# A change to a kernel

A Trainium2 kernel in Tile. Each change is traced through the code before it is run; then its result is given, and at the end why.

## The inputs

From the reference program:

~~~python
D_MODEL = 1024
BATCH = 1
SEQ = 1024
DEPTH = 1
GRID_W = 64
CTX_LEN = 256
HEAD_DIM = 64
N_Q_HEADS = 8
N_KV_HEADS = 2
GROUP = N_Q_HEADS // N_KV_HEADS
WINDOW = 128
BLOCK = 128
ROPE_THETA = 10000.0
N_FOURIER_GROUPS = 4
FOURIER_GROUP_CH = 128
FOURIER_W = N_FOURIER_GROUPS * FOURIER_GROUP_CH
Q_W = N_Q_HEADS * HEAD_DIM
KV_W = N_KV_HEADS * HEAD_DIM
IN_W = Q_W + 2 * KV_W + FOURIER_W + 2 * D_MODEL
D_FF = 2816
CONV_WIDTH = 3
EPS = 1e-6
NEG = -1e30
kernel_name = "hybrid_swa_fnet_convffn_dit_block"
_drawn_inputs = setup_inputs
def setup_inputs(seed: int = 0) -> dict:
    key = jax.random.key(seed)
    ks = jax.random.split(key, 19)
    f32 = jnp.float32
    D = D_MODEL
    def nrm(k, shape, s):
        return jax.random.normal(k, shape, f32) * s
    return {
        'x': nrm(ks[0], (BATCH, SEQ, D), 1.0),
        'c': nrm(ks[1], (BATCH, D), 1.0),
        'ctx': nrm(ks[2], (BATCH, CTX_LEN, D), 1.0),
        'c_ctx': nrm(ks[3], (D,), 1.0),
        'w_mod': nrm(ks[4], (DEPTH, D, 6 * D), 0.5 * D ** -0.5),
        'b_mod': nrm(ks[5], (DEPTH, 6 * D), 0.01),
        'g_pre1': 1.0 + nrm(ks[6], (DEPTH, D), 0.05),
        'g_post1': 1.0 + nrm(ks[7], (DEPTH, D), 0.05),
        'g_pre2': 1.0 + nrm(ks[8], (DEPTH, D), 0.05),
        'g_post2': 1.0 + nrm(ks[9], (DEPTH, D), 0.05),
        'w_in': nrm(ks[10], (DEPTH, D, IN_W), D ** -0.5),
        'sink': nrm(ks[11], (DEPTH, N_Q_HEADS), 0.5),
        'w_pa': nrm(ks[12], (DEPTH, Q_W, D), Q_W ** -0.5),
        'w_pf': nrm(ks[13], (DEPTH, FOURIER_W, D), FOURIER_W ** -0.5),
        'w_out': nrm(ks[14], (DEPTH, D, D), D ** -0.5),
        'w_up': nrm(ks[15], (DEPTH, D, 2 * D_FF), D ** -0.5),
        'conv_w': nrm(ks[16], (DEPTH, CONV_WIDTH, D_FF), CONV_WIDTH ** -0.5),
        'conv_b': nrm(ks[17], (DEPTH, D_FF), 0.01),
        'w_down': nrm(ks[18], (DEPTH, D_FF, D), D_FF ** -0.5),
    }
def setup_inputs(seed=0):
    import zlib
    import numpy as np
    out = dict(_drawn_inputs(seed))
    spreads = {}
    factors = {'b_mod': 3.678,
     'g_pre1': 3.364,
     'g_post1': 3.702,
     'g_pre2': 2.998,
     'g_post2': 3.798,
     'sink': 64.0,
     'conv_b': 28.297}
    for name, (base, spread) in spreads.items():
        noise = np.random.default_rng([zlib.crc32(name.encode()), seed]).standard_normal(out[name].shape)
        drawn = base * np.exp(spread * noise) if base else spread * noise
        out[name] = __import__('jax').numpy.asarray(drawn.astype(out[name].dtype))
    for name, factor in factors.items():
        out[name] = (out[name] * factor).astype(out[name].dtype)
    return out
~~~

## The kernel

This version passes the check below. Parts that the changes do not touch are left out, as marked.

~~~python
import math
from contextlib import ExitStack
import numpy as np
import concourse.bass as bass
import concourse.tile as tile
from concourse import mybir
from concourse._compat import with_exitstack
F = mybir.dt.float32
R = mybir.dt.float32r
AF = mybir.ActivationFunctionType
ALU = mybir.AluOpType
AX = mybir.AxisListType
P = 128
D = 1024
S = 1024
L = 256
NT = S // P
KT = D // P
NH, NKV, HD, GRP = 8, 2, 64, 4
FF = 2816
NF = FF // P
EPS = 1e-6
SCALE = HD ** -0.5
Q0, K0, V0, F0, GA0, GF0 = 0, 512, 640, 768, 1280, 2304
NEG = -1e30
VC, VCC, VG1, VG2, VSH1, VSC1, VSH2, VSC2, VCB, VCW = 0, 8, 16, 24, 32, 40, 48, 56, 64, 86
VROWS = VCW + 3 * NF
def fbits(ap):
    return ap.bitcast(F)
@with_exitstack
def block_kernel(ctx: ExitStack, tc: tile.TileContext, t: dict, out: bass.AP, dbg: dict):
    nc = tc.nc
    PSUM = bass.MemoryType.PSUM
    def pool(name, bufs=1, side=None, space=None):
        kw = {}
        if side:
            kw["side"] = side
        if space:
            kw["space"] = space
        return tc.alloc_tile_pool(name=name, bufs=bufs, reuse_waits="tile", **kw) if space != bass.MemoryType.DRAM else tc.alloc_tile_pool(name=name, bufs=bufs, space=space)
# ... lines 41 to 43 left out
    def dscr(name, shape, dtype=F):
        return dram.tile(shape, dtype, tag=name, name=name)
    def s(name, dtype=F):
        return spool.tile([P, 512], dtype, tag="s", name=name, bufs=40)
    load = nc.sync.dma_start
    store = nc.sync.dma_start
    copy = nc.scalar.copy
    def tt(out, a, b, op, eng=None):
        return (eng or nc.vector).tensor_tensor(out=out, in0=a, in1=b, op=op)
    def add(out, a, b, eng=None):
        return tt(out, a, b, ALU.add, eng)
    def sub(out, a, b, eng=None):
        return tt(out, a, b, ALU.subtract, eng)
    def mul(out, a, b, eng=None):
        return tt(out, a, b, ALU.mult, eng)
    def split(hi, lo, src, hi_eng="act"):
        if hi_eng == "act":
            copy(hi, src)
        else:
            nc.vector.tensor_copy(hi, src)
        sub(lo, src, fbits(hi))
    def mm3(ps, a, b, start, stop):
        (ah, al), (bh, bl) = a, b
        nc.tensor.matmul(ps, ah, bh, start=start, stop=False, skip_group_check=True)
        nc.tensor.matmul(ps, ah, bl, start=False, stop=False, skip_group_check=True)
        nc.tensor.matmul(ps, al, bh, start=False, stop=stop, skip_group_check=True)
    ident = const.tile([P, P], F, name="ident")
    load(out=ident, in_=t["ident"])
    ones = const.tile([P, P], F, name="ones")
    nc.vector.memset(ones, 1.0)
    vec = const.tile([P, VROWS], F, name="vec")
    sv = const.tile([P, 16], F, name="sv")
    ax = const.tile([P, 2, KT], F, name="ax")
    sx = const.tile([P, 2, KT], F, name="sx")
    a2 = const.tile([P, KT], F, name="a2")
    s2 = const.tile([P, KT], F, name="s2")
# ... lines 80 to 87 left out
    def tiny(name, n, bufs=4, dtype=F):
        return small.tile([P, n], dtype, tag=f"ty{n}", name=name, bufs=bufs)
    def rstd_of(parts, name):
# ... lines 91 to 97 left out
        n1 = tiny(f"n1{name}", 1, 16)
        nc.vector.scalar_tensor_tensor(out=n1, in0=r, scalar=v, in1=r, op0=ALU.mult, op1=ALU.mult)
        nc.vector.tensor_scalar(out=n1, in0=n1, scalar1=-0.5, scalar2=1.5, op0=ALU.mult, op1=ALU.add)
        r2 = tiny(f"r2{name}", 1, 16)
        mul(r2, r, n1)
        return r2
    def transpose8(xn, psf, name):
        res = []
        for kh in range(2):
            pt = psf(f"pt{name}{kh}")
            for k in range(4):
                nc.tensor.transpose(pt[:, k * P:(k + 1) * P], xn[kh][:, k * P:(k + 1) * P], ident)
            res.append(pt)
        return res
    MOV = {"P1": "B11", "P2": "B21", "P3": "B22", "P4": "T4n", "P5": "T1", "P6": "T2", "P7": "T3"}
    OPS = ("B11", "B21", "T2", "T1", "T3", "T4n", "B22")
    def hb_tiles(hp, ops, n, ta="ha", tb="hb"):
        res = {}
        for o in ops:
            a = [hp.tile([P, 3, 512], R, tag=ta, name=f"{o}a{i}", bufs=n) for i in range(2)]
            b = [hp.tile([P, 1, 512], R, tag=tb, name=f"{o}b{i}", bufs=n) for i in range(2)]
            res[o] = list(zip(a, b))
        return res
    def hb_put(hb, o, c, src):
        src = src.rearrange("p (k n) -> p k n", k=4)
        for i, ks in ((0, slice(0, 3)), (1, slice(3, 4))):
            split(*(x[i][:, :, c * P:(c + 1) * P] for x in hb[o]), src[:, ks, :])
    def moving(hb):
        return {o: [[a[:, 0, :], a[:, 1, :], a[:, 2, :], b[:, 0, :]] for a, b in hb[o]] for o in hb}
    def hb_rest(hb, h, t2):
        for c in range(4):
            sub(t2[c], h[c, 1], t2[c], nc.gpsimd)
            hb_put(hb, "T4n", c, t2[c])
        for c in range(4):
            hb_put(hb, "B22", c, h[c + 4, 1])
    START = [(0, "P1"), (1, "P1"), (0, "P5"), (1, "P5"), (0, "P2"), (1, "P2"), (0, "P6"), (1, "P6"), (0, "P7"), (1, "P7"), (0, "P4"), (0, "P3")]
    STA = {"P1": "A11", "P2": "A12", "P3": "S4", "P4": "A22", "P5": "S1", "P6": "S2", "P7": "S3"}
    BANK = {"P1": "X", "P6": "X", "P7": "X", "P4": "X", "P5": "Y", "P3": "Y", "P2": "Z"}
    FIRST = {"P1", "P5", "P2"}
    def wino_items(n, start=()):
        items = list(start)
        for i in range(n + 1):
            for p in ("P1", "P2", "P4", "P3", "P6", "P5", "P7"):
                j = i - 1 if p in ("P4", "P3") else i
                if 0 <= j < n and (j, p) not in items:
                    items.append((j, p))
        return items
    def wino(pairs, items, psf, hooks):
        st = [dict() for _ in pairs]
        def do_load(j, keys=("A11", "A21", "A12", "A22")):
            ld, _, nm, _, nk = pairs[j]
            for k in keys:
                if k not in st[j]:
                    st[j][k] = s(f"{k}_{nm}")[:, :nk * P]
                    ld(k, st[j][k])
        def do_add(j, o):
# ... lines 154 to 156 left out
            if o == "S1":
                d[o] = s(f"{o}_{nm}")[:, :w]
                add(d[o], d["A21"], d["A22"], nc.gpsimd)
            elif o == "S3":
                d[o] = d["A21"]
                sub(d[o], d["A11"], d["A21"], nc.gpsimd)
            elif o == "S2":
                d[o] = d["A11"]
                sub(d[o], d["S1"], d["A11"], nc.gpsimd)
# ... lines 166 to 168 left out
        def do_conv(j, p):
            if p in st[j]:
                return
            nm, w = pairs[j][2], pairs[j][4] * P
            st[j][p] = (s(f"h{p}_{nm}", R)[:, :w], s(f"l{p}_{nm}", R)[:, :w])
            split(*st[j][p], st[j][STA[p]])
            rest(j)
        def rest(j):
            if "P1" in st[j] and "S3" in st[j]:
                do_add(j, "S2")
                if "P2" in st[j]:
                    do_add(j, "S4")
        def do_mm(j, p):
            d, (_, _, nm, hb, nk) = st[j], pairs[j]
            b = BANK[p]
            if p in FIRST:
                d[b] = psf(f"{b}_{nm}")
            hi, lo = d[p]
            bh, bl = hb[MOV[p]]
            for k in range(nk):
                mm3(d[b], (hi[:, k * P:(k + 1) * P], lo[:, k * P:(k + 1) * P]), (bh[k], bl[k]),
                    p in FIRST and k == 0, k == nk - 1)
        def do_evac(j, p):
            d, ev, nm = st[j], pairs[j][1], pairs[j][2]
            if p in ("P1", "P6", "P7"):
                d["s" + p] = s(f"sn{p}_{nm}")
                copy(d["s" + p], d["X"])
            q = {"P2": (11, "Z", "sP1"), "P3": (12, "Y", "sP6"), "P4": (21, "X", None), "P7": (22, "Y", "sP7")}.get(p)
            return ev(q[0], d[q[1]], d.get(q[2])) if q else None
# ... lines 198 to 200 left out
        def lead(k):
            for ahead, what in ((11, "l"), (5, "a"), (3, "c")):
                if 0 <= k + ahead < m:
                    j, p = items[k + ahead]
                    if what == "c":
                        do_conv(j, p)
                    elif j not in seen[what]:
                        seen[what].add(j)
                        if what == "l":
# ... lines 210 to 214 left out
        def main(k):
            do_mm(*items[k])
            with tc.high_priority(offset=300):
                post[k + 1] = do_evac(*items[k])
            if post.get(k):
                post[k]()
        def run(k0, k1):
            for k in range(k0, k1):
                for h in hooks.get(k, ()):
                    h()
                lead(k)
                if k >= 0:
                    main(k)
            if k1 == m and post.get(m):
                post[m]()
        def mm(k):
            do_mm(*items[k])
        def evac(k):
            post[k + 1] = do_evac(*items[k])
            if post.get(k):
                post[k]()
        return run, lead, main, do_load, do_conv, do_add, mm, evac
    psA = pool("psA", 1, space=PSUM)
    def ps(name):
        return psA.tile([P, 512], F, tag="ps", name=name, bufs=8)
    for r0 in range(0, VROWS, P):
        nr = min(P, VROWS - r0)
        vt = s(f"vt{r0}")
        load(out=vt[:nr, :P], in_=t["vecs"][r0:r0 + nr, :])
        pv = ps(f"pv{r0}")
        nc.tensor.transpose(pv[:, :nr], vt[:nr, :P], ident[:nr, :nr])
        copy(vec[:, r0:r0 + nr], pv[:, :nr])
    nc.scalar.activation(out=sv, in_=vec[:, VC:VC + 16], func=AF.Sigmoid)
    mul(sv, sv, vec[:, VC:VC + 16])
    hbp = pool("hb1", 1, side="right")
    hb = hb_tiles(hbp, ("B11", "T1"), 4, "ga", "gb")
    misc = pool("miscW", 1, side="left")
    x_in = t["x"]
    w_mod = t["w_mod"]
    hraw = {}
    def wm_load(k, c0):
        wm = misc.tile([P, 512], F, tag="wm", name=f"wm{c0}_{k}", bufs=6)
        load(out=wm, in_=w_mod[k * P:(k + 1) * P, c0:c0 + 512])
        return wm
    xs, wms = {}, {}
    junk = misc.tile([P, 512], F, tag="junk", name="junk")
    def x_load(tk):
        xs[tk] = [s(f"x{tk}{i}") for i in range(2)]
        for i in range(2):
            load(out=xs[tk][i], in_=x_in[tk * P:(tk + 1) * P, i * 512:(i + 1) * 512])
    def wm_stage(q):
        for w in range(2):
            for k2 in range(KT // 2):
                i = w * 4 + k2
                if i == 7 and q % 2:
                    a = misc.tile([P, 512], F, tag="wm", name=f"wm{q}", bufs=6)
                elif (q % 2 * 8 + i) % 3 == 0:
                    st_.append(hbp.tile([P, 3, 512], F, tag="ha", name=f"ws{q}{i}", bufs=10))
                    a = st_[-1][:, 0, :]
                else:
                    a = st_[-1][:, (q % 2 * 8 + i) % 3, :]
                wms[q, w, k2] = a.rearrange("p (k c) -> p k c", k=2)
                c0 = w * D + q * 256
                load(out=wms[q, w, k2], in_=w_mod[k2 * 256:(k2 + 1) * 256, c0:c0 + 256].rearrange("(k p) c -> p k c", p=P))
    st_ = []
    def x_square(tk):
        if tk % 2 == 0:
            xss[tk] = tiny(f"ss{tk}", 4, 16)
        ss = xss[tk - tk % 2]
        for i in range(2):
            nc.scalar.activation(out=junk, in_=xs[tk][i], func=AF.Square, accum_out=ss[:, tk % 2 * 2 + i:tk % 2 * 2 + i + 1])
    xss = {}
    def x_scale(tk):
        ss, nm = xss[tk], f"x{tk}"
        v = tiny(f"v{nm}", 2, 8)
        add(v, ss[:, 0:4:2], ss[:, 1:4:2])
        nc.vector.tensor_scalar(out=v, in0=v, scalar1=1.0 / D, scalar2=EPS, op0=ALU.mult, op1=ALU.add)
        sq = tiny(f"sq{nm}", 2, 8)
        nc.scalar.activation(out=sq, in_=v, func=AF.Sqrt)
        r = tiny(f"r{nm}", 2, 8)
        nc.vector.reciprocal(out=r, in_=sq)
        n1 = tiny(f"n1{nm}", 2, 8)
        mul(n1, r, r)
        mul(n1, n1, v)
        nc.vector.tensor_scalar(out=n1, in0=n1, scalar1=-0.5, scalar2=1.5, op0=ALU.mult, op1=ALU.add)
        r2 = tiny(f"r2{nm}", 2, 8)
        mul(r2, r, n1)
        for t_ in range(2):
            xt = xs[tk + t_]
            nc.vector.tensor_scalar_mul(xt[0], xt[0], r2[:, t_:t_ + 1])
            nc.gpsimd.tensor_scalar(out=xt[1], in0=xt[1], scalar1=r2[:, t_:t_ + 1], scalar2=1.0, op0=ALU.mult, op1=ALU.mult)
    def affine(out, src, kh, eng, ks):
        for k in ks:
            a, b = ax[:, 0, kh * 4 + k:kh * 4 + k + 1], sx[:, 0, kh * 4 + k:kh * 4 + k + 1]
            o, i = out[:, k * P:(k + 1) * P], src[:, k * P:(k + 1) * P]
            if eng is None:
                nc.scalar.activation(out=o, in_=i, func=AF.Identity, scale=a, bias=b)
            else:
                eng.tensor_scalar(out=o, in0=i, scalar1=a, scalar2=b, op0=ALU.mult, op1=ALU.add)
    def x_turn(tk):
        pt = transpose8(xs[tk], ps, f"x{tk}")
        hraw[tk, 1] = s(f"hr{tk}1")
        (nc.vector.tensor_copy if tk % 2 else copy)(hraw[tk, 1], pt[1])
        xs[tk] = pt[0]
    def x_first(tk, ks=range(4)):
        if ks[0] == 0:
            hraw[tk, 0] = s(f"hr{tk}0")
        affine(hraw[tk, 0], xs[tk], 0, nc.vector if tk % 2 else None, ks)
    def x_second(tk, ks, eng):
        affine(hraw[tk, 1], hraw[tk, 1], 1, eng, ks)
    modp = {}
    def mod_mm(q):
        acc = ps(f"ad{q}")
        for w in range(2):
            for k in range(KT):
                nc.tensor.matmul(acc[:2, w * 256:(w + 1) * 256], sv[:, k:16:8], wms[q, w, k // 2][:, k % 2, :],
                                 start=k == 0, stop=k == KT - 1)
        modp[q] = acc
    def mod_end(q):
        row = small.tile([2, 512], F, tag="row", name=f"row{q}", bufs=2)
        nc.vector.tensor_copy(row, modp[q][:2, :])
        pm = ps(f"pm{q}")
        for i in range(4):
            nc.tensor.transpose(pm[:, 2 * i:2 * i + 2], row[:, i * P:(i + 1) * P], ident[:2, :2])
        modp[q] = pm
        mod_vec(q, 0)
    def mod_vec(q, c):
        pm = modp[q]
        k0, ks = 2 * q, slice(2 * q, 2 * q + 2)
        add(sx[:, c, ks], pm[:, c:4:2], vec[:, VSH1 + k0:VSH1 + k0 + 2])
        add(ax[:, c, ks], pm[:, 4 + c:8:2], vec[:, VSC1 + k0:VSC1 + k0 + 2])
        nc.vector.scalar_tensor_tensor(out=ax[:, c, ks], in0=ax[:, c, ks], scalar=1.0, in1=vec[:, VG1 + k0:VG1 + k0 + 2],
                                       op0=ALU.add, op1=ALU.mult)
    w_in = t["w_in"]
    ropet = [[misc.tile([P, 512], F, tag=f"rope{i}{h}", name=f"rope{i}{h}") for h in range(2)] for i in range(2)]
    def rope_load():
        for i in range(2):
            for h in range(2):
                load(out=ropet[i][h], in_=t["rope"][i, :, h * 512:(h + 1) * 512])
    SWAP = [(i + 16) % 32 for i in range(32)]
    def w_quads(w, c1, c2):
        def ld(key, q):
            c, kh = (c1, c2)[int(key[1]) - 1], int(key[2]) - 1
            load(out=q.rearrange("p (k c) -> p k c", k=4),
                 in_=w[kh * 512:(kh + 1) * 512, c:c + P].rearrange("(k p) c -> p k c", p=P))
        return ld
    def raw_evac(post, name):
        def ev(q, pst, sn):
            d = s(f"c{q}_{name}")
            if sn is None:
                copy(d, pst)
            else:
                add(d, pst, sn)
            return lambda: post(q // 10 - 1, q % 10 - 1, d)
        return ev
    def rope_split(src, h, name):
        sh = s(f"sh{name}")
        nc.vector.stream_shuffle(sh, src, SWAP)
        mul(sh, sh, ropet[1][h], nc.gpsimd)
        mul(src, src, ropet[0][h])
        add(src, src, sh, nc.gpsimd)
        hi, lo = s(f"rh{name}", R), s(f"rl{name}", R)
        split(hi, lo, src)
        return hi, lo
    def post_kv(m, h, d):
        if m == 0:
            hi, lo = rope_split(d, h, f"k{h}")
            store(out=kh_d[:, h * 512:(h + 1) * 512], in_=fbits(hi))
            store(out=kl_d[:, h * 512:(h + 1) * 512], in_=fbits(lo))
        else:
            store(out=v_d[:, h * 512:(h + 1) * 512], in_=d)
    def post_q(j):
        def post(m, h, d):
            r = (j + m) * P
            hi, lo = rope_split(d, h, f"q{j + m}{h}")
            store(out=qh_d[r:r + P, h * 512:(h + 1) * 512], in_=fbits(hi))
            store(out=ql_d[r:r + P, h * 512:(h + 1) * 512], in_=fbits(lo))
        return post
    def post_g(j):
        def post(m, h, d):
            nc.scalar.activation(out=d, in_=d, func=AF.Sigmoid)
            store(out=(sga_d, sgf_d)[m][j * P:(j + 1) * P, h * 512:(h + 1) * 512], in_=d)
        return post
    ft = {}
    def post_f(j):
        def post(m, h, d):
            ft[j + m, h] = d
        return post
    mov = moving(hb)
    def w_in_pair(c1, c2, post, nm):
        return (w_quads(w_in, c1, c2), raw_evac(post, nm), nm, mov, 4)
    def g_pair(j):
        return w_in_pair(GA0 + j * P, GF0 + j * P, post_g(j), f"g{j}")
    pairs = []
    for j in range(6):
        pairs.append(g_pair(j))
        if j == 1:
            pairs.append(w_in_pair(K0, V0, post_kv, "kv"))
        if j in (2, 4):
            pairs.append(w_in_pair(Q0 + (j - 2) * P, Q0 + (j - 1) * P, post_q(j - 2), f"q{j - 2}"))
    pairs += [w_in_pair(F0 + j * P, F0 + (j + 1) * P, post_f(j), f"f{j}") for j in (0, 2)]
    pairs += [g_pair(j) for j in (6, 7)]
    items = wino_items(len(pairs), START)
    hooks = {}
    def at(k, *fns):
        hooks.setdefault(k, []).extend(fns)
    def gate_rows(i, h):
        def done(acc):
            pg = ps(f"pg{i}{h}")
            nc.tensor.matmul(pg, ones, acc, start=True, stop=True)
            bt, gp = s(f"bt{i}{h}"), s(f"gp{i}{h}")
            load(out=bt, in_=t["rows"][2 * i:2 * i + 1, h * 512:(h + 1) * 512].to_broadcast([P, 512]))
            load(out=gp, in_=t["rows"][2 * i + 1:2 * i + 2, h * 512:(h + 1) * 512].to_broadcast([P, 512]))
            add(bt, pg, bt)
            mul(bt, bt, gp, nc.gpsimd)
            store(out=gt_d[i, :, h * 512:(h + 1) * 512], in_=bt)
        return done
    def col_vec(w, h):
        def done(acc):
            pc = ps(f"pc{w}{h}")
            for k in range(4):
                nc.tensor.matmul(pc[:, k:k + 1], acc[:, k * P:(k + 1) * P], ones[:, 0:1], start=True, stop=True)
            ks = slice(h * 4, h * 4 + 4)
            if w == 0:
                add(s2[:, ks], pc[:, :4], vec[:, VSH2 + h * 4:VSH2 + h * 4 + 4])
            else:
                add(a2[:, ks], pc[:, :4], vec[:, VSC2 + h * 4:VSC2 + h * 4 + 4])
                nc.vector.scalar_tensor_tensor(out=a2[:, ks], in0=a2[:, ks], scalar=1.0, in1=vec[:, VG2 + h * 4:VG2 + h * 4 + 4],
                                               op0=ALU.add, op1=ALU.mult)
        return done
    groups = []
    for h in range(2):
        for c0, done in ((2 * D, gate_rows(0, h)), (3 * D, col_vec(0, h)), (4 * D, col_vec(1, h)), (5 * D, gate_rows(1, h))):
            groups.append((c0 + h * 512, done))
    wmt, accs = {}, {}
    def adaln_load(i):
        wmt[i] = wm_load(i % KT, groups[i // KT][0])
    def adaln_step(i):
        g, k = divmod(i, KT)
        if k == 0:
            accs[g] = s(f"acc{g}")
            nc.vector.tensor_scalar_mul(accs[g], wmt[i], sv[:, 0:1])
        else:
            nc.vector.scalar_tensor_tensor(out=accs[g], in0=wmt[i], scalar=sv[:, k:k + 1], in1=accs[g], op0=ALU.mult, op1=ALU.add)
    A0 = 18
    for i in range(64):
        at(A0 + i, lambda i=i: adaln_load(i))
        at(A0 + i + 4, lambda i=i: adaln_step(i))
        if i % KT == KT - 1:
            at(A0 + i + 7, lambda g=i // KT: groups[g][1](accs[g]))
    hcr, hc, cxt, wkv = {}, {}, {}, {}
    def ctx_norm(i):
        xt = [s(f"cx{i}{h}") for h in range(2)]
        ss = tiny(f"css{i}", 2, 8)
        for h in range(2):
            load(out=xt[h], in_=t["ctx"][i * P:(i + 1) * P, h * 512:(h + 1) * 512])
            junk = s(f"jc{i}{h}")
            nc.scalar.activation(out=junk, in_=xt[h], func=AF.Square, accum_out=ss[:, h:h + 1])
        r = rstd_of(ss, f"c{i}")
        for h in range(2):
            nc.vector.tensor_scalar_mul(xt[h], xt[h], r)
        cxt[i] = xt
    def ctx_turn(i):
        for kh, pt in enumerate(transpose8(cxt[i], ps, f"c{i}")):
            for k in range(4):
                kk = kh * 4 + k
                if i == 0 and k % 2 == 0:
                    hcr[kk // 2] = s(f"hcr{kk // 2}")
                o = (kk % 2) * L + i * P
                nc.vector.tensor_scalar(out=hcr[kk // 2][:, o:o + P], in0=pt[:, k * P:(k + 1) * P], scalar1=ax[:, 1, kk:kk + 1],
                                        scalar2=sx[:, 1, kk:kk + 1], op0=ALU.mult, op1=ALU.add)
    def ctx_split():
        for j in range(4):
            hc[j] = (s(f"hch{j}", R), s(f"hcl{j}", R))
            split(*hc[j], hcr[j])
    fold = {}
    tu = small.tile([P, 8], F, tag="tu", name="tu")
    tu2 = small.tile([P, 8], F, tag="tu2", name="tu2")
    pt_ = small.tile([P, 16], F, tag="pt_", name="pt_")
# ... lines 494 to 510 left out
    NI = len(items)
    at(NI - 13, lambda: ctx_norm(0), lambda: ctx_norm(1))
    for g in range(4):
        at(NI - 10 + 2 * g, lambda g=g: fold_group(g))
    at(NI - 8, lambda: ctx_turn(0))
    at(NI - 6, lambda: ctx_turn(1))
    at(NI - 4, ctx_split)
    run, lead, main, pre, conv, sums, mm, evac = wino(pairs, items, ps, hooks)
    with tc.manual_schedule():
        for tk in range(4):
# ... lines 521 to 529 left out
        wm_stage(2)
        wm_stage(3)
        for j in range(2):
            pre(j, ("A12",))
        rope_load()
        hb.update(hb_tiles(hbp, [o for o in OPS if o not in hb], 10))
        mov.update(moving(hb))
        x_square(0)
        x_square(1)
        x_scale(0)
        x_square(2)
        x_square(3)
        x_scale(2)
        for tk in range(4):
            x_turn(tk)
        mod_mm(0)
        mod_end(0)
        mod_mm(1)
        for tk in range(4):
            x_first(tk, (0, 1))
        mod_end(1)
        for tk in range(4):
            x_first(tk, (2, 3))
        for tk in range(4):
            hb_put(hb, "B11", tk, hraw[tk, 0])
            if tk % 2:
                conv(tk // 2, "P1")
        mm(0)
        mod_vec(0, 1)
        mod_vec(1, 1)
        for j in range(2):
            sums(j, "S1")
            sums(j, "S3")
        for tk in range(4, NT):
            x_square(tk)
            if tk % 2:
                x_scale(tk - 1)
        x_turn(4)
        x_turn(5)
        mm(1)
        x_turn(6)
        x_turn(7)
        evac(0)
        mod_mm(2)
        for tk in range(4, NT):
            x_first(tk)
        evac(1)
        for tk in range(4, NT):
            sub(hraw[tk - 4, 0], hraw[tk, 0], hraw[tk - 4, 0], nc.gpsimd)
            hb_put(hb, "T1", tk - 4, hraw[tk - 4, 0])
        conv(0, "P5")
        conv(1, "P5")
        mod_end(2)
        engs = (nc.vector, None, nc.gpsimd, nc.vector)
        for c in range(NT):
            x_second(c, (0, 1), engs[c % 4])
        mod_vec(2, 1)
        mm(2)
        mod_mm(3)
        mod_end(3)
        mm(3)
        for c in range(4):
            x_second(c, (2, 3), engs[c % 4])
            hb_put(hb, "B21", c, hraw[c, 1])
        mod_vec(3, 1)
        conv(0, "P2")
        conv(1, "P2")
        evac(2)
        evac(3)
        mm(4)
        t2s = {}
        for c in range(4):
            x_second(c + 4, (2, 3), engs[c % 4])
            t2s[c] = s(f"t2a{c}")
            sub(t2s[c], hraw[c + 4, 1], hraw[c, 0], nc.gpsimd if c % 2 else None)
            hb_put(hb, "T2", c, t2s[c])
        for k in range(-12, 6):
# ... lines 607 to 614 left out
    run(6, len(items))
    misc.release()
    hbp.release()
    mid = pool("mid", 1, side="right")
    def m2(name, dtype=F):
        return mid.tile([P, 512], dtype, tag="m", name=name, bufs=28)
    def mp(name, w, dtype=F):
        return mid.tile([P, 640], dtype, tag="p", name=name, bufs=12)[:, :w]
    def m4(name, dtype=F):
        return mid.tile([P, 1024], dtype, tag="l", name=name, bufs=6)
# ... lines 625 to 636 left out
    load(out=c128[:, :2 * P], in_=t["dftc"])
    alt = s("alt")
    load(out=alt, in_=t["alt"].to_broadcast([P, 512]))
    pkv = [ps(f"pkv{m}") for m in range(2)]
    for j in range(4):
        wr = s(f"wkv{j}")
        load(out=wr.rearrange("p (k c) -> p k c", k=2), in_=w_in[j * 256:(j + 1) * 256, K0:K0 + 256].rearrange("(k p) c -> p k c", p=P))
        wh, wl = s(f"wkvh{j}", R), s(f"wkvl{j}", R)
        split(wh, wl, wr)
        for k in range(2):
            for m in range(2):
                o = k * 256 + m * P
                mm3(pkv[m][:, :L], (wh[:, o:o + P], wl[:, o:o + P]), tuple(x[:, k * L:(k + 1) * L] for x in hc[j]),
                    j == 0 and k == 0, j == 3 and k == 1)
    kc = m2("kc", R)
    kcs = s("kcs", R)
    split(kcs[:, :L], kcs[:, L:], pkv[0][:, :L])
    for kv in range(NKV):
        load(out=fbits(kc[0:64, kv * L:(kv + 1) * L]), in_=fbits(kcs[kv * 64:(kv + 1) * 64, :L]))
        load(out=fbits(kc[64:128, kv * L:(kv + 1) * L]), in_=fbits(kcs[kv * 64:(kv + 1) * 64, L:]))
# ... lines 657 to 659 left out
    def v_stack(i, src):
        pv = ps(f"pvs{i}")
        for k in range(2):
            nc.tensor.transpose(pv[:, k * P:(k + 1) * P], src[:, k * P:(k + 1) * P], ident)
        vt = m2(f"vst{i}", R)
        hi = vt.rearrange("p (b x d) -> p b x d", b=4, x=2)
        pvv = pv[:, :256].rearrange("p (b d) -> p b d", b=4)
        copy(hi[:, :, 0, :], pvv)
        sub(hi[:, :, 1, :], pvv, fbits(hi[:, :, 0, :]))
        vst[2 * i] = (vt, 0)
        vst[2 * i + 1] = (vt, 2 * P)
    vT = [s(f"vT{h}") for h in range(2)]
    for h in range(2):
        load(out=vT[h], in_=v_d[:, h * 512:(h + 1) * 512])
# ... lines 674 to 677 left out
    for kv in range(NKV):
        kt_ = m4(f"kst{kv}", R)
        load(out=fbits(kt_[0:64, :]), in_=kh_d[kv * 64:(kv + 1) * 64, :])
        load(out=fbits(kt_[64:128, :]), in_=kl_d[kv * 64:(kv + 1) * 64, :])
        kst.append(kt_)
    ptu = ps("ptu")
    nc.tensor.matmul(ptu[:, :8], c128[:, :P], tu, start=True, stop=True)
    tuo = small.tile([P, 8], F, tag="tuo", name="tuo")
    nc.vector.tensor_copy(tuo, ptu[:, :8])
# ... lines 687 to 689 left out
    def ps1(name, tag="ps", bufs=2):
        return psB.tile([P, 512], F, tag=tag, name=name, bufs=bufs)
    four, chan = {}, {}
    def dft_chan(g):
        chan[g] = []
        for w in range(2):
            pa_ = ps1(f"pab{g}{w}", "pt")
            for j in range(4):
                nc.tensor.matmul(pa_[:, j * P:(j + 1) * P], fold[g][w][:, j * P:(j + 1) * P], c128[:, w * P:(w + 1) * P], start=True, stop=True)
            hi, lo = s(f"abh{g}{w}", R), s(f"abl{g}{w}", R)
            split(hi, lo, pa_)
            chan[g].append((hi, lo))
    def dft_pos(g):
        pq = [ps1(f"ppq{g}{w}") for w in range(2)]
# ... lines 704 to 706 left out
        tmp = s(f"ftm{g}")
        nc.vector.scalar_tensor_tensor(out=tmp, in0=alt, scalar=tuo[:, 4 + g:5 + g], in1=pq[0], op0=ALU.mult, op1=ALU.add)
        o0, o1 = s(f"fr0{g}"), s(f"fr1{g}")
        sub(o0, tmp, pq[1])
# ... lines 711 to 715 left out
    mask = miscA.tile([P, 1152], F, tag="mask", name="mask")
    load(out=mask, in_=t["mask"])
    snk = miscA.tile([P, NH], F, tag="snk", name="snk")
    load(out=snk, in_=t["sink"].to_broadcast([P, NH]))
    nsnk = miscA.tile([P, NH], F, tag="nsnk", name="nsnk")
    nc.vector.tensor_scalar_mul(nsnk, snk, -1.0)
    aT = {(kv, h): m4(f"aT{kv}{h}") for kv in range(NKV) for h in range(2)}
    def att_load(b, kv):
        nm = f"{b}{kv}"
        qs = []
        for i, src in enumerate((qh_d, ql_d)):
            q_ = miscA.tile([P, 512], R, tag="q", name=f"qs{nm}{i}", bufs=6)
            for half in range(2):
                load(out=fbits(q_[half * 64:half * 64 + 64, :]).rearrange("p (g q) -> p g q", g=GRP),
                     in_=src[kv * 256:(kv + 1) * 256, b * P:(b + 1) * P].rearrange("(g d) q -> d g q", d=HD))
            qs.append(q_)
        return qs
    class Unit:
        def __init__(self, b, kv):
            self.b, self.kv, self.nm = b, kv, f"{b}{kv}"
            self.k0, self.k1 = max(0, b - 1), min(NT, b + 2)
            self.nl = (self.k1 - self.k0) * P
            self.w = self.nl + L
            mo = P if b == 0 else 0
            self.mk = mask[:, 640:640 + self.w] if b == NT - 1 else mask[:, mo:mo + self.w]
            self.tiles = list(range(self.k0, self.k1)) + [8, 9]
            self.qs = att_load(b, kv)
            self.pt, self.parts = [], {}
        def score(self, g):
# ... lines 745 to 747 left out
            ssc = psB.tile([P, 1024], F, tag="ss", name=f"ss{self.nm}{g}", bufs=2)
            for i in range(2):
                nc.tensor.matmul(ssc[:, lo:512], self.qs[i][:, g * P:(g + 1) * P], kst[self.kv][:, self.k0 * P:self.k1 * P], start=i == 0, stop=i == 1)
            for i in range(2):
                nc.tensor.matmul(ssc[:, 512:768], self.qs[i][:, g * P:(g + 1) * P], kc[:, self.kv * L:(self.kv + 1) * L], start=i == 0, stop=i == 1)
            p_ = mp(f"p{self.nm}{g}", self.w)
            nc.vector.tensor_tensor_reduce(out=p_, in0=ssc[:, lo:768], in1=self.mk, op0=ALU.add, op1=ALU.max, scale=1.0,
                                           scalar=-3.0e38, accum_out=self.mx[:, g:g + 1])
            self.pt.append(p_)
        def guard(self):
            hs = slice(self.kv * GRP, self.kv * GRP + GRP)
            self.m = tiny(f"nm{self.nm}", 4, 16)
            nc.vector.scalar_tensor_tensor(out=self.m, in0=self.mx, scalar=-SCALE, in1=nsnk[:, hs], op0=ALU.mult, op1=ALU.min)
            self.es, self.sm = tiny(f"es{self.nm}", 4, 16), tiny(f"sm{self.nm}", 4, 16)
            add(self.es, snk[:, hs], self.m)
            nc.scalar.activation(out=self.es, in_=self.es, func=AF.Exp)
        def exp(self, g):
            nc.scalar.activation(out=self.pt[g], in_=self.pt[g], func=AF.Exp, scale=SCALE, bias=self.m[:, g:g + 1], accum_out=self.sm[:, g:g + 1])
        def norm(self):
            add(self.sm, self.sm, self.es)
            nc.vector.reciprocal(out=self.sm, in_=self.sm)
            for g in range(GRP):
                nc.gpsimd.tensor_scalar(out=self.pt[g], in0=self.pt[g], scalar1=self.sm[:, g:g + 1], scalar2=1.0, op0=ALU.mult, op1=ALU.mult)
        def turn(self, j):
            pp = ps1(f"pp{self.nm}{j}", "pt")
            for g in range(GRP):
                nc.tensor.transpose(pp[:, g * P:(g + 1) * P], self.pt[g][:, j * P:(j + 1) * P], ident)
            self.parts[j] = (m2(f"ph{self.nm}{j}", R), m2(f"pl{self.nm}{j}", R))
            split(*self.parts[j], pp)
        def prod(self, j):
            if j == 0:
                self.po = ps1(f"po{self.nm}")
            n = len(self.tiles)
            vt, off = vst[self.tiles[j]]
            v_ = vt[:, off + self.kv * P:off + (self.kv + 1) * P]
            for i in range(2):
                nc.tensor.matmul(self.po, v_, self.parts[j][i], start=j == 0 and i == 0, stop=j == n - 1 and i == 1, skip_group_check=True)
        def fold(self):
            tp = m2(f"tp{self.nm}")
            copy(tp[64:128, :], self.po[0:64, :])
            a4 = aT[self.kv, self.b // 4].rearrange("p (k n) -> p k n", k=2)
            c0 = (self.b % 4) * P
            for e in range(2):
                add(a4[e * 64:(e + 1) * 64, :, c0:c0 + P],
                    self.po[64:128, :].rearrange("p (k e n) -> p k e n", k=2, e=2)[:, :, e, :],
                    tp[64:128, :].rearrange("p (k e n) -> p k e n", k=2, e=2)[:, :, e, :])
    def merge_w(w, j, nm):
        raw = s(f"w{nm}{j}")
        load(out=raw.rearrange("p (k c) -> p k c", k=4), in_=w[:, j * P:(j + 1) * P].rearrange("(k p) c -> p k c", p=P))
        hi, lo = s(f"wh{nm}{j}", R), s(f"wl{nm}{j}", R)
        split(hi, lo, raw)
        return hi, lo
    pfw, pfs = {}, {}
    def pf_weights(j):
        if j < KT:
            pfw[j] = merge_w(t["w_pf"], j, "pf")
# ... lines 804 to 817 left out
    def att_split(h):
        for kv in range(NKV):
            for k in range(2):
                j = kv * 2 + k
                ah[j, h] = (s(f"ah{j}{h}", R), s(f"al{j}{h}", R))
                split(*ah[j, h], aT[kv, h][:, k * 512:(k + 1) * 512])
# ... lines 824 to 846 left out
    def pf_half(i):
        return lambda part: pf_tile(i // 2, i % 2, part)
    U = [(b, kv) for b in range(NT) for kv in range(NKV)]
    NU = len(U)
    def unit(i):
        if 0 <= i < NU and isinstance(U[i], tuple):
            U[i] = Unit(*U[i])
        return U[i] if 0 <= i < NU else None
# ... lines 855 to 875 left out
    def ps(name):
        return psC.tile([P, 512], F, tag="ps", name=name, bufs=8)
    hbl = pool("hbl", 1, side="left")
    miscO = pool("miscO", 1, side="left")
    G1 = [miscO.tile([P, 512], F, tag=f"G1{h}", name=f"G1{h}") for h in range(2)]
    for h in range(2):
        load(out=G1[h], in_=gt_d[0, :, h * 512:(h + 1) * 512])
    def so(name):
        return miscO.tile([P, 512], F, tag="so", name=name, bufs=9)
    ow = pool("ow", 1, side="right")
    def o2(name, tag, n):
        return ow.tile([P, 512], R, tag=tag, name=name, bufs=n)
    msp, wo, w0s = {}, {}, []
    def wo_load(k, h):
        raw = s(f"wor{k}{h}")
        load(out=raw, in_=t["w_out"][k * P:(k + 1) * P, h * 512:(h + 1) * 512])
        if h == 0:
            if k == 0:
                w0 = [hbl.tile([P, 3, 512], R, tag="ha", name=f"w0a{i}", bufs=4)[:, j, :] for i in range(4) for j in range(3)]
                w0s.extend(w0 + [hbl.tile([P, 1, 512], R, tag="hb", name=f"w0b{i}", bufs=4)[:, 0, :] for i in range(4)])
            wo[k, h] = (w0s[2 * k], w0s[2 * k + 1])
        else:
            wo[k, h] = (o2(f"woh{k}{h}", "w1", 16), o2(f"wol{k}{h}", "w1", 16))
        split(*wo[k, h], raw)
# ... lines 900 to 902 left out
        load(out=sg, in_=sga_d[j * P:(j + 1) * P, h * 512:(h + 1) * 512])
        load(out=mf, in_=mf_d[j * P:(j + 1) * P, h * 512:(h + 1) * 512])
# ... lines 905 to 918 left out
    ssy = small.tile([P, NT, 2], F, tag="ssy", name="ssy")
    def y_mm(tk, h):
        y = ps(f"y{tk}{h}")
        ts_ = slice((tk % 4) * P, (tk % 4) * P + P)
        for k in range(KT):
            mm3(y, tuple(x[:, ts_] for x in msp[k, tk // 4]), wo[k, h], k == 0, k == KT - 1)
        if h == 1:
            xr[tk] = [so(f"xr{tk}{i}") for i in range(2)]
            for i in range(2):
                load(out=xr[tk][i], in_=x_in[tk * P:(tk + 1) * P, i * 512:(i + 1) * 512])
        nc.scalar.activation(out=so(f"jy{tk}{h}"), in_=y, func=AF.Square, accum_out=ssy[:, tk, h:h + 1])
        return y
# ... lines 931 to 945 left out
    def y_turn(tk):
        for kh, pt in enumerate(transpose8(zn[tk], ps, f"z{tk}")):
            h2[tk, kh] = s(f"h2{tk}{kh}")
            for k in range(4):
                kk = kh * 4 + k
                if kh == 0:
                    nc.scalar.activation(out=h2[tk, kh][:, k * P:(k + 1) * P], in_=pt[:, k * P:(k + 1) * P], func=AF.Identity,
                                         scale=a2[:, kk:kk + 1], bias=s2[:, kk:kk + 1])
                else:
                    nc.vector.tensor_scalar(out=h2[tk, kh][:, k * P:(k + 1) * P], in0=pt[:, k * P:(k + 1) * P], scalar1=a2[:, kk:kk + 1],
                                            scalar2=s2[:, kk:kk + 1], op0=ALU.mult, op1=ALU.add)
# ... lines 957 to 977 left out
    HF = NF // 2
    CH = [(c, min(3, HF - c)) for c in range(0, HF, 3)]
    g_d = {(c, kh): dscr(f"g_d{c}{kh}", [nk * P, S]) for c, (_, nk) in enumerate(CH) for kh in range(2)}
    def up_pair(f):
        gt = {}
        def finish():
            u = ubuf[f % 2]
            cw = [vec[:, VCW + w * NF + f:VCW + w * NF + f + 1] for w in range(3)]
            tb = miscF[0].tile([P, S], F, tag="tb", name=f"tb{f}", bufs=2)
# ... lines 987 to 1012 left out
    def d_load(c, kh, n):
        k0, nk = CH[c]
        res = []
        for k in range(nk):
            raw = s(f"wd{c}{kh}{n}{k}")
            r = (kh * HF + k0 + k) * P
            load(out=raw, in_=w_down[r:r + P, n * 512:(n + 1) * 512])
            res.append(raw)
        return res
    def d_put(c, o, src):
        slot = (c * 7 + OPS.index(o)) % 9
        parts = []
        for i in range(2):
            if slot < 7:
                hp, n = (hbl, 4) if slot < 2 else (hbp, 10)
                a = hp.tile([P, 3, 512], R, tag="ha", name=f"d{o}{c}{i}", bufs=n)
                parts.append([a[:, k, :] for k in range(3)])
            else:
                hp, n = (hbl, 4) if slot == 7 and i == 0 else (hbp, 10)
                parts.append([hp.tile([P, 1, 512], R, tag="hb", name=f"d{o}{c}{i}{k}", bufs=n)[:, 0, :] for k in range(3)])
# ... lines 1033 to 1035 left out
    def d_prep(c):
        R_ = {}
        nk = CH[c][1]
        def b11():
            R_[11] = d_load(c, 0, 0)
            d_put(c, "B11", R_[11])
        def b21():
            d_put(c, "B21", d_load(c, 1, 0))
        def tees():
            R_[12] = d_load(c, 0, 1)
            R_[22] = d_load(c, 1, 1)
            for k in range(nk):
                sub(R_[11][k], R_[12][k], R_[11][k], nc.gpsimd)
            R_["T2"] = [s(f"dT2{c}{k}") for k in range(nk)]
            for k in range(nk):
                sub(R_["T2"][k], R_[22][k], R_[11][k])
            for k in range(nk):
                sub(R_[12][k], R_[22][k], R_[12][k], nc.gpsimd)
        def t4():
            r = d_load(c, 1, 0)
            for k in range(nk):
                sub(R_["T2"][k], r[k], R_["T2"][k], nc.gpsimd)
# ... lines 1058 to 1061 left out
    ssd = small.tile([P, NT, 2], F, tag="ssd", name="ssd")
    x1t = {}
    def y_tile(i, n):
        if (i * 2 + n) < 5:
            return s(f"yd{i}{n}")
        return miscD[0].tile([P, 512], F, tag="yd", name=f"yd{i}{n}", bufs=11)
    def down_pair(c, m):
        k0, nk = CH[c]
        last = c == len(CH) - 1
        def ld(key, q):
            i, kh = int(key[1]) - 1, int(key[2]) - 1
            load(out=q.rearrange("p (k c) -> p k c", k=nk),
                 in_=g_d[c, kh][:, (2 * m + i) * P:(2 * m + i + 1) * P].rearrange("(k p) c -> p k c", p=P))
# ... lines 1075 to 1102 left out
            def post():
                add(y, y, sn, None if last and m == NT // 2 - 1 else nc.gpsimd)
                if last:
                    finish(i, n)
            return post
        return ev, ld
    START = [(0, "P1"), (1, "P1"), (0, "P2"), (1, "P2"), (0, "P6"), (1, "P6"), (0, "P5"), (1, "P5"), (0, "P7"), (1, "P7"), (0, "P4"), (0, "P3")]
# ... lines 1110 to 1127 left out
    def swap_misc():
        miscF[0].release()
        miscD.append(pool("miscD", 1, side="left"))
    def load_g2():
        for h in range(2):
            G2.append(s(f"G2{h}"))
            load(out=G2[h], in_=gt_d[1, :, h * 512:(h + 1) * 512])
# ... lines 1135 to 1148 left out
    for i in range(2):
        u = miscF[0].tile([P, S + 2], F, tag=f"u{i}", name=f"u{i}")
# ... lines 1151 to 1160 left out
    def t_one(c):
        sub(h2[c, 0], h2[c + 4, 0], h2[c, 0])
        t2[c] = s(f"t2f{c}")
        sub(t2[c], h2[c + 4, 1], h2[c, 0])
        sub(h2[c + 4, 0], h2[c + 4, 1], h2[c + 4, 0], nc.gpsimd)
        hb_put(hb, "T2", c, t2[c])
# ... lines 1167 to 1236 left out
def kernel(**inputs):
    import concourse.bacc as _bacc
    from concourse.bass_utils import run_bass_kernel_spmd as _run
    a = _arrays({k: np.asarray(v) for k, v in inputs.items()})
    nc = _bacc.Bacc("TRN2", target_bir_lowering=False, num_devices=1, dynamic_dma_scratch_size=2048)
    t = {k: nc.dram_tensor(f"in_{k}", v.shape, mybir.dt.from_np(v.dtype), kind="ExternalInput").ap() for k, v in a.items()}
    o = nc.dram_tensor("out_0", (S, D), F, kind="ExternalOutput").ap()
    with tile.TileContext(nc, schedule_with_timeline_sim=True) as tc:
        block_kernel(tc, t, o, {})
    r = _run(nc, [{f"in_{k}": v for k, v in a.items()}], core_ids=[0])
    return r.results[0]["out_0"].reshape(1, S, D)
~~~

## The check

Each version is built for the chip and then run in the instruction-level simulator with its race detector on. The run must end, and the outputs must be finite and agree with the reference within bounds. A version can fail by a data race, a semaphore race, a deadlock, NaN or inf, wrong values, a read of memory that it has not written, or a refusal by the build. The simulator fills memory that was never written with NaN and refuses most reads of bytes that still belong to an earlier tile. Tile gives a tile its slot at its first write; tiles of one tag take their slots in the order in which the code first writes them, while other ready work may be reordered; a deadlock over slots is found when the kernel is built.

## Change 1, to the kernel above

~~~diff
--- before.py
+++ after.py
@@ -262,20 +262,20 @@
         xs[tk] = [s(f"x{tk}{i}") for i in range(2)]
         for i in range(2):
             load(out=xs[tk][i], in_=x_in[tk * P:(tk + 1) * P, i * 512:(i + 1) * 512])
+    def wm_quarter(a, q, k):
+        load(out=a.rearrange("p (w c) -> p w c", w=2),
+             in_=w_mod[k * P:(k + 1) * P, :2 * D].rearrange("p (w c) -> p w c", w=2)[:, :, q * 256:(q + 1) * 256])
     def wm_stage(q):
-        for w in range(2):
-            for k2 in range(KT // 2):
-                i = w * 4 + k2
-                if i == 7 and q % 2:
-                    a = misc.tile([P, 512], F, tag="wm", name=f"wm{q}", bufs=6)
-                elif (q % 2 * 8 + i) % 3 == 0:
+        for k in range(KT):
+            i = q % 2 * 8 + k
+            if i == 15:
+                a = misc.tile([P, 512], F, tag="wm", name=f"wm{q}", bufs=6)
+            else:
+                if i % 3 == 0:
                     st_.append(hbp.tile([P, 3, 512], F, tag="ha", name=f"ws{q}{i}", bufs=10))
-                    a = st_[-1][:, 0, :]
-                else:
-                    a = st_[-1][:, (q % 2 * 8 + i) % 3, :]
-                wms[q, w, k2] = a.rearrange("p (k c) -> p k c", k=2)
-                c0 = w * D + q * 256
-                load(out=wms[q, w, k2], in_=w_mod[k2 * 256:(k2 + 1) * 256, c0:c0 + 256].rearrange("(k p) c -> p k c", p=P))
+                a = st_[-1][:, i % 3, :]
+            wms[q, k] = a
+            wm_quarter(a, q, k)
     st_ = []
     def x_square(tk):
         if tk % 2 == 0:
@@ -323,12 +323,23 @@
     def x_second(tk, ks, eng):
         affine(hraw[tk, 1], hraw[tk, 1], 1, eng, ks)
     modp = {}
+    def mod_acc(q, ks):
+        if ks[0] == 0:
+            modp[q] = s(f"ma{q}")
+        for k in ks:
+            if k == 0:
+                nc.vector.tensor_scalar_mul(modp[q], wms[q, k], sv[:, 0:1])
+            else:
+                nc.vector.scalar_tensor_tensor(out=modp[q], in0=wms[q, k], scalar=sv[:, k:k + 1], in1=modp[q], op0=ALU.mult, op1=ALU.add)
+    def mod_sum(q, c, acc):
+        pm = ps(f"pm{q}{c}")
+        for i in range(4):
+            nc.tensor.matmul(pm[:, i:i + 1], acc[:, i * P:(i + 1) * P], ones[:, 0:1], start=True, stop=True)
+        mod_vec(q, c, pm[:, :4])
     def mod_mm(q):
         acc = ps(f"ad{q}")
-        for w in range(2):
-            for k in range(KT):
-                nc.tensor.matmul(acc[:2, w * 256:(w + 1) * 256], sv[:, k:16:8], wms[q, w, k // 2][:, k % 2, :],
-                                 start=k == 0, stop=k == KT - 1)
+        for k in range(KT):
+            nc.tensor.matmul(acc[:2, :], sv[:, k:16:8], wms[q, k], start=k == 0, stop=k == KT - 1)
         modp[q] = acc
     def mod_end(q):
         row = small.tile([2, 512], F, tag="row", name=f"row{q}", bufs=2)
@@ -336,13 +347,12 @@
         pm = ps(f"pm{q}")
         for i in range(4):
             nc.tensor.transpose(pm[:, 2 * i:2 * i + 2], row[:, i * P:(i + 1) * P], ident[:2, :2])
-        modp[q] = pm
-        mod_vec(q, 0)
-    def mod_vec(q, c):
-        pm = modp[q]
+        for c in range(2):
+            mod_vec(q, c, pm[:, c:8:2])
+    def mod_vec(q, c, pm):
         k0, ks = 2 * q, slice(2 * q, 2 * q + 2)
-        add(sx[:, c, ks], pm[:, c:4:2], vec[:, VSH1 + k0:VSH1 + k0 + 2])
-        add(ax[:, c, ks], pm[:, 4 + c:8:2], vec[:, VSC1 + k0:VSC1 + k0 + 2])
+        add(sx[:, c, ks], pm[:, 0:2], vec[:, VSH1 + k0:VSH1 + k0 + 2])
+        add(ax[:, c, ks], pm[:, 2:4], vec[:, VSC1 + k0:VSC1 + k0 + 2])
         nc.vector.scalar_tensor_tensor(out=ax[:, c, ks], in0=ax[:, c, ks], scalar=1.0, in1=vec[:, VG1 + k0:VG1 + k0 + 2],
                                        op0=ALU.add, op1=ALU.mult)
     w_in = t["w_in"]
@@ -442,26 +452,32 @@
                 nc.vector.scalar_tensor_tensor(out=a2[:, ks], in0=a2[:, ks], scalar=1.0, in1=vec[:, VG2 + h * 4:VG2 + h * 4 + 4],
                                                op0=ALU.add, op1=ALU.mult)
         return done
-    groups = []
+    groups = [(q, 8, lambda acc, q=q: mod_sum(q, 1, acc)) for q in range(2)]
     for h in range(2):
         for c0, done in ((2 * D, gate_rows(0, h)), (3 * D, col_vec(0, h)), (4 * D, col_vec(1, h)), (5 * D, gate_rows(1, h))):
-            groups.append((c0 + h * 512, done))
+            groups.append((c0 + h * 512, 0, done))
     wmt, accs = {}, {}
     def adaln_load(i):
-        wmt[i] = wm_load(i % KT, groups[i // KT][0])
+        g, k = divmod(i, KT)
+        if g < 2:
+            wmt[i] = misc.tile([P, 512], F, tag="wm", name=f"wmc{i}", bufs=6)
+            wm_quarter(wmt[i], g, k)
+        else:
+            wmt[i] = wm_load(k, groups[g][0])
     def adaln_step(i):
         g, k = divmod(i, KT)
+        o = groups[g][1] + k
         if k == 0:
             accs[g] = s(f"acc{g}")
-            nc.vector.tensor_scalar_mul(accs[g], wmt[i], sv[:, 0:1])
+            nc.vector.tensor_scalar_mul(accs[g], wmt[i], sv[:, o:o + 1])
         else:
-            nc.vector.scalar_tensor_tensor(out=accs[g], in0=wmt[i], scalar=sv[:, k:k + 1], in1=accs[g], op0=ALU.mult, op1=ALU.add)
-    A0 = 18
-    for i in range(64):
+            nc.vector.scalar_tensor_tensor(out=accs[g], in0=wmt[i], scalar=sv[:, o:o + 1], in1=accs[g], op0=ALU.mult, op1=ALU.add)
+    A0 = 8
+    for i in range(80):
         at(A0 + i, lambda i=i: adaln_load(i))
         at(A0 + i + 4, lambda i=i: adaln_step(i))
         if i % KT == KT - 1:
-            at(A0 + i + 7, lambda g=i // KT: groups[g][1](accs[g]))
+            at(A0 + i + 7, lambda g=i // KT: groups[g][2](accs[g]))
     hcr, hc, cxt, wkv = {}, {}, {}, {}
     def ctx_norm(i):
         xt = [s(f"cx{i}{h}") for h in range(2)]
@@ -539,15 +555,16 @@
         x_scale(0)
         x_square(2)
         x_square(3)
+        mod_acc(0, (0, 1))
         x_scale(2)
         for tk in range(4):
             x_turn(tk)
-        mod_mm(0)
-        mod_end(0)
-        mod_mm(1)
+        mod_acc(0, range(2, 8))
+        mod_sum(0, 0, modp[0])
+        mod_acc(1, range(8))
         for tk in range(4):
             x_first(tk, (0, 1))
-        mod_end(1)
+        mod_sum(1, 0, modp[1])
         for tk in range(4):
             x_first(tk, (2, 3))
         for tk in range(4):
@@ -555,8 +572,6 @@
             if tk % 2:
                 conv(tk // 2, "P1")
         mm(0)
-        mod_vec(0, 1)
-        mod_vec(1, 1)
         for j in range(2):
             sums(j, "S1")
             sums(j, "S3")
@@ -583,7 +598,6 @@
         engs = (nc.vector, None, nc.gpsimd, nc.vector)
         for c in range(NT):
             x_second(c, (0, 1), engs[c % 4])
-        mod_vec(2, 1)
         mm(2)
         mod_mm(3)
         mod_end(3)
@@ -591,7 +605,6 @@
         for c in range(4):
             x_second(c, (2, 3), engs[c % 4])
             hb_put(hb, "B21", c, hraw[c, 1])
-        mod_vec(3, 1)
         conv(0, "P2")
         conv(1, "P2")
         evac(2)
~~~

### Trace

1. The diff, hunk by hunk.
- `wm_quarter` and `wm_stage`: `wms[q, k]` is now a [128,512] slice holding a shift and a scale quarter for row block k. Tags `ha` (`hbp`) and `wm` (`misc`).
- `mod_acc`, `mod_sum`: new Vector sums into tag `s`, and a ones matmul into PSUM tile `pm{q}{c}`.
- `mod_mm`: one 512-column group of 8 matmuls. `mod_end` and `mod_vec`: new column indexing, with both c values done at once.
- `groups`: 10 entries, with an offset into `sv`. `adaln_load` and `adaln_step` follow it.
- `A0` goes from 18 to 8 and the loop from 64 to 80.
- Manual order: `mod_mm`/`mod_end` for q 0 and 1 become `mod_acc`/`mod_sum`; the late `mod_vec` calls go.

2. Shapes of `wm_quarter`. `w_mod[k*P:(k+1)*P, :2*D]` is [128,2048], viewed as [128,2,1024], then sliced to 256 columns at `q * 256`. For q=3 that is 768..1023 in each half. The destination is [128,2,256]. The columns are w*D + q*256, as the removed `c0` had them. The rows are k*128 + p, matching `sv` column k. The shapes agree.

3. Slots of `wm_stage`. For q=0, i = 0..7 opens tiles at 0, 3, 6. For q=1, i = 8..14 opens at 9, 12, and i=8 uses index 2 of the tile from i=6. i=15 takes `wm`. Five `ha` tiles serve two q, ten serve four, with `bufs=10`. The remaining hb operands are five, hence ten `ha` tiles in the same slots. Their first write is `hb_put(hb, "B21", ...)`, issued after `mod_mm(3)`; `mod_acc(0)` and `mod_acc(1)` come earlier still. Every reader of the staged weights precedes the reuse.

4. Does `mod_acc` give the product that `mod_mm` gave? ma[p,c] = sum over k of wms[q,k][p,c]*sv[p,k], k=0 by `tensor_scalar_mul`, k=7 last. `mod_sum` multiplies acc[:, i*128:(i+1)*128] transposed by `ones[:, 0:1]`, summing over partitions into column i. i=0,1 are shift and i=2,3 scale, which `pm[:, 0:2]` and `pm[:, 2:4]` read. Each matmul has `start=True` in one bank. The Trainium skill (PSUM) says such a start clears bits but not data, so the four single-matmul columns survive. The two-part call `(0, 1)` then `range(2, 8)` allocates only once, since `ks[0] == 0` holds only in the first.

5. `mod_end` for q 2 and 3. Transpose i writes columns 2i and 2i+1, so `pm[:, c:8:2]` gives i=0..3 for image c, four columns. `add(sx[:, c, ks], pm[:, 0:2], ...)` has one PSUM input and one SBUF input on Vector. This is legal and the values match.

6. Who writes `ax[:, 1]` and `sx[:, 1]` for q 0 and 1 now? Groups 0 and 1 do, with o = 8+k, the `VCC` half of `sv`. Their `done` hooks fall at 8+7+7=22 and 8+15+7=30. The readers are in `ctx_turn`, at NI-8 and NI-6. These come later if NI is about 90; NI is counted next.

7. NI by hand. `pairs`: six `g_pair` in the loop, one kv after j=1, two q at j=2 and 4, two f, two more g. That is 6+1+2+2+2 = 13. `wino_items` emits each (j, p) once, j in 0..12 and 7 products: 91 items. `ctx_turn` is at 83 and 85, so step 6 closes.

8. Do all the hooks lie inside the run? `run(6, len(items))` loops `for k in range(k0, k1)`, k = 6..90, and calls `hooks.get(k, ())`. Before the change, i=63 loaded at 18+63=81, stepped at 85 and finished at 88: all within 90. Now:
- i=0: load 8, step 12.
- i=40: load 48, step 52.
- i=71 (end of group 8): load 79, step 83, done 86.
- i=78: load 86, step 90.
- i=79: load 87, step 8+79+4 = 91, done 8+79+7 = 94.
Keys 91 and 94 are never reached. After its loop `run` only calls `post[m]()`, not hooks. The left-out lines after `for k in range(-12, 6)` precede this run; nothing printed serves keys above 90.

9. What is lost? Group 9 is the last: the first two are the c=1 entries, then four for h=0 and four for h=1, so group 9 is `(5 * D + 512, 0, gate_rows(1, 1))`. `accs[9]` lacks its k=7 term, and `done` never runs. That `done` alone contains `store(out=gt_d[i, :, h * 512:(h + 1) * 512], in_=bt)` for i=1, h=1. So `gt_d[1, :, 512:1024]` is never stored.

10. Is it read? `load_g2` does `load(out=G2[h], in_=gt_d[1, :, h * 512:(h + 1) * 512])` for h in 0 and 1. With h=1 it reads exactly the unwritten half of the scratch. It is needed for the right half of the output through the second gate. The read is of never-written memory on every schedule; NaN would follow from it.

11. Remaining places, briefly. The `wm` tag has 6 slots and loads lead steps by 4, so it suffices; `wm3` is read by `mod_mm(3)` before hook 8. The tile for i=79 is loaded with no reader, which takes a slot but blocks nobody after it, since no `wm` follows. PSUM: `pm00` and `pm10` sit beside four kept `pt0` tiles, six of eight banks, and are freed by their `mod_vec`. Tag `s` gains `ma0` and `ma1`, which die before the heavy part. Accumulators then start at hook 12 rather than 22, one chain at a time; the exact live count there depends on left-out lines.

12. Forecast. The certain fault is the pair of hooks at 91 and 94 beyond the last index 90, which leaves the h=1 half of the second gate unwritten before `load_g2` reads it. The first failure should be a read of memory never written, with NaN in the output as its consequence if the read itself is not reported. A slot deadlock in tag `s` is only possible and ranks below.

Verdict before the run: it reads memory that it has not written, or goes out of bounds (chance of passing: 3 in 100).

### Result

The version produced NaN or inf.

~~~text
NonfiniteError: gt_d_82 has 65536 nan elements, 100%
~~~

## Trying a fix

Steps 8 to 10 found this fault. The message's 65536 elements are 128 x 512, the part `gt_d[1, :, 512:1024]` that only the hook at key 94 stores; 100% says none of it was written. The step at key 91 must also be brought within index 90.

~~~diff
--- before.py
+++ after.py
@@ -476,7 +476,7 @@
     for i in range(80):
         at(A0 + i, lambda i=i: adaln_load(i))
-        at(A0 + i + 4, lambda i=i: adaln_step(i))
+        at(min(A0 + i + 4, len(items) - 1), lambda i=i: adaln_step(i))
         if i % KT == KT - 1:
-            at(A0 + i + 7, lambda g=i // KT: groups[g][2](accs[g]))
+            at(min(A0 + i + 7, len(items) - 1), lambda g=i // KT: groups[g][2](accs[g]))
     hcr, hc, cxt, wkv = {}, {}, {}, {}
     def ctx_norm(i):
~~~

Key 90 now runs the step of i=78, the step of i=79, then `gate_rows(1, 1)`, in list order, so the sum is complete and stored before `load_g2`. No earlier key moves. The new risk is `pg11` and three tag `s` tiles at the very end of the run, two keys later than before the change; slots there rest partly on left-out lines. Wrong values hidden by the NaN are a smaller risk. Chance of passing: 88 in 100.

The patched version passed the check.

The pass confirms that the two dropped hooks were the fault and that the values agree with the reference; the patched version was not run on a chip. The patch cures the fault, since the sum is completed and the store is issued. It keeps the whole change and gives up only spacing at the end: the last step follows its load by three keys instead of four, and its `done` shares the step's key. Lowering `A0` to 4 is not a plain alternative, since whether keys 4 and 5 run rests on left-out lines.

## Why change 1 failed

The rule that decides comes from the code: `run` looks up hooks only for the indices it visits, so a hook registered beyond the last index is dropped silently. Before the change `A0 = 18` with 64 entries kept the largest key inside the run.

A chip would be harmed too (not run): the gate half would be whatever the scratch held, so the right half of the output would be wrong.

The trace in hindsight. The cause was right, but the form was named differently: step 12 says "The first failure should be a read of memory never written", while the message reports NaN in `gt_d`, which fits step 10's "NaN would follow from it". Step 8 decided the case, and steps 9 and 10 traced the missing store to its reader. Recounting steps 3, 6, 7 and 8 gives the same numbers: ten `ha` tiles, hooks 22 and 30, 91 items, i=71 done at 86. Step 11 left the live count of tag `s` open because of left-out lines. The result shows that the build finished, so no slot deadlock occurred, and the patched version, which keeps these accumulators, passes.

To carry over. When a change adds entries to a list of hooks keyed by loop index, compute the last entry's largest key, its offset included, and compare it with the last index the loop visits; then find which store a dropped hook held.
